# A change to a kernel

A Trainium2 kernel in raw Bass for eight cores. Each change is traced through the code before it is run; then its result is given, and at the end why.

## The inputs

From the reference program:

~~~python
D_MODEL = 2048
BATCH = 1
SEQ = 256
DEPTH = 1
MEM_LEN = 256
LRU_WIDTH = 2048
LRU_BLOCKS = 16
LRU_BLOCK_DIM = LRU_WIDTH // LRU_BLOCKS
CONV_WIDTH = 4
LRU_C = 8.0
DIFF_HEADS = 8
DIFF_HEAD_DIM = 128
DIFF_V_DIM = 2 * DIFF_HEAD_DIM
DIFF_QK_WIDTH = DIFF_HEADS * 2 * DIFF_HEAD_DIM
DIFF_WIDTH = DIFF_HEADS * DIFF_V_DIM
ROT_DIM = DIFF_HEAD_DIM // 4
ROPE_THETA = 500000.0
Q_BLOCK = 128
MEM_HEADS = 4
MEM_HEAD_DIM = 384
MEM_WIDTH = MEM_HEADS * MEM_HEAD_DIM
N_BRANCHES = 3
PEER_HEADS = 8
N_KEYS = 128
N_EXPERTS = N_KEYS * N_KEYS
PEER_TOPK = 16
PEER_KEY_DIM = 256
PEER_SUBKEY_DIM = PEER_KEY_DIM // 2
PEER_TOKEN_BLOCK = 128
DEEPNORM_ALPHA = (2 * DEPTH) ** 0.25
DEEPNORM_BETA = (8 * DEPTH) ** -0.25
LN_EPS = 1e-5
IN_SPLITS = (LRU_WIDTH, LRU_WIDTH, DIFF_QK_WIDTH, DIFF_QK_WIDTH, DIFF_WIDTH, MEM_WIDTH, N_BRANCHES * D_MODEL)
IN_WIDTH = sum(IN_SPLITS)
kernel_name = "hybrid_rglru_diffattn_memxattn_peer"
~~~

The reference program's inputs, by name, type and shape, before any split over the cores:

~~~text
x: float32 [1, 256, 2048]
mem: float32 [1, 256, 2048]
positions: int32 [1, 256]
w_in: float32 [1, 2048, 17920]
b_gate: float32 [1, 6144]
conv_w: float32 [1, 4, 2048]
conv_b: float32 [1, 2048]
lru_w_a: float32 [1, 2, 16, 128, 128]
lru_b_a: float32 [1, 2, 2048]
lru_w_i: float32 [1, 2, 16, 128, 128]
lru_b_i: float32 [1, 2, 2048]
lru_lambda: float32 [1, 2, 2048]
diff_lambda: float32 [1, 4, 128]
diff_subln: float32 [1, 256]
w_mem_kv: float32 [1, 2048, 3072]
w_branch_lru: float32 [1, 2048, 2048]
w_branch_diff: float32 [1, 2048, 2048]
w_branch_mem: float32 [1, 1536, 2048]
w_out: float32 [1, 2048, 2048]
ln1_g: float32 [1, 2048]
ln1_b: float32 [1, 2048]
peer_w_q: float32 [1, 2048, 2048]
peer_sub_keys: float32 [1, 8, 2, 128, 128]
peer_u: float32 [1, 16384, 2048]
peer_v: float32 [1, 16384, 2048]
ln2_g: float32 [1, 2048]
ln2_b: float32 [1, 2048]
~~~

## The kernel

This version passes the check below. Parts that the changes do not touch are left out, as marked.

~~~python
import math
from contextlib import ExitStack
import concourse.bass as bass
from concourse import mybir
f32, i32, u32 = mybir.dt.float32, mybir.dt.int32, mybir.dt.uint32
ALU = mybir.AluOpType
ACT = mybir.ActivationFunctionType
AX = mybir.AxisListType
P = 128
CORES = 8
D = 2048
TOK = 256
OWN = TOK // CORES
KT = D // P
KQ = 4
WIDE = 512
UNIT = KQ * WIDE
MEM = 256
MEM_HEADS, MEM_DIM = 4, 384
MEM_W = MEM_HEADS * MEM_DIM
MB = MEM_W // P
MC = MEM_DIM // P
HEADS, HD = 8, 128
VD = 2 * HD
HJ = 2 * HEADS
ROT, HALF_ROT, THETA = 32, 16, 500000.0
QSCALE, MSCALE = HD ** -0.5, MEM_DIM ** -0.5
LAM_INIT = 0.8 - 0.6 * math.exp(0.0)
ALPHA = 2.0 ** 0.25
EPS = 1e-5
PH, NK, TOPK = 8, 128, 16
HALF_H = PH // 2
REP = P // OWN
GATHERS = OWN * PH * TOPK // P
LOWEST = -3.0e38
COL_GATE, COL_AX, COL_Q, COL_K, COL_V, COL_MQ, COL_G = 0, 2048, 4096, 6144, 8192, 10240, 11776
V_CONV, V_CONVB, V_GATE, V_BA, V_LAM, V_SUB, V_LN, V_DL, V_OWN, V_ALL = 0, 64, 80, 128, 192, 224, 226, 290, 294, 302
PAIRS = 6
RAW = 2 * PAIRS
def groups_of(family, count, chunks=KQ, first=0):
    return [(family, g, j) for g in range(first, first + count) for j in range(chunks)]
# ... lines 42 to 54 left out
    order += [("out", g, j) for j in range(KQ) for g in range(4)] + groups_of("wq", 4)
    return order
ORDER = chunk_order()
NCH = len(ORDER)
AT = {c: m for m, c in enumerate(ORDER)}
BANK_N, BANK_S, BANK_W, BANK_T = (0, 1), (2, 3), (4, 5), (6, 7)
BANK_OUT = BANK_N + BANK_W
def chunk_width(m):
    return MC * WIDE if ORDER[m][0] == "mk" else KQ * MEM_DIM if ORDER[m][0] == "mv" else UNIT
AT_WORD = [0]
for _m in range(0, NCH, 2):
    AT_WORD.append(AT_WORD[-1] + chunk_width(_m) + chunk_width(_m + 1))
def result_groups():
    out, flip = [], 0
    for m, (fam, g, j) in enumerate(ORDER):
        if fam in ("ax", "k"):
            continue
        if fam == "v":
            if j == KQ - 1:
                out += [(fam, 2 * g + hh, m, BANK_N[hh], VD) for hh in range(2)]
                flip = 0
        elif fam == "out":
            if j == KQ - 1:
                out.append((fam, g, m, BANK_OUT[g], WIDE))
                flip = 0
        elif fam == "mk":
            out.append((fam, KQ * g + j, m, BANK_N[1], WIDE))
        elif fam == "q":
            if j == KQ - 1:
                out.append((fam, g, m, BANK_N[0], WIDE))
        elif j == (2 if fam == "mem" else KQ - 1):
            out.append((fam, g, m, BANK_N[flip], MEM_DIM if fam == "mv" else WIDE))
            flip ^= 1
    return out
GROUPS = result_groups()
GROUP_AT = {(fam, g): n for n, (fam, g, *_) in enumerate(GROUPS)}
ENDING = {}
for _n, _g in enumerate(GROUPS):
    ENDING.setdefault(_g[2], []).append(_n)
def before_on_bank(n):
    return max((k for k in range(n) if GROUPS[k][3] == GROUPS[n][3]), default=-1)
AX_AT = [AT["ax", i, 0] for i in range(KT)]
K_AT = [AT["k", i, 0] for i in range(KT)]
MK_END, MV_END, V_END = AT["mk", 3, 3], AT["mv", 3, 3], AT["v", 3, 3]
OUT_END, G_END, K_END = AT["out", 3, 3], AT["g", 11, 3], K_AT[-1]
LRU_DONE = AX_AT[-1] + 9
LAST = NCH + 6
MS = MK_END + 2
ME = MS + KT // 2
PM = ME + 4
DS = K_END + 4
XT = DS + 2
ON = V_END + 3
PICK, XR = (OUT_END + 8, NCH - 1), OUT_END + 9
SECOND, TURN = 2, 7
FIRST = TOPK // 2
CHOSEN = {0: 1, FIRST: 2, GATHERS // 2: 3}
LRU_LOAD = {AX_AT[2 * r] - 2 if r else 0: r for r in range(KT // 2)}
MEM_LOAD, KEY_LOAD = AX_AT[-1] + 10 + RAW, V_END + 1 + RAW
def late(n):
    fam, _, end, _, _ = GROUPS[n]
    if fam == "wq":
        return end, end, end
    if fam == "out":
        return end + 2, min(end + 2, OUT_END), min(end + 3, OUT_END + 2)
    return end + 2, end + 2, end + 3
EVAC, FOLD, TAKE = ({} for _ in range(3))
for _n in range(len(GROUPS)):
    for _table, _m in zip((EVAC, FOLD, TAKE), late(_n)):
        _table.setdefault(_m, []).append(_n)
def layer(nc, t_in, out):
    ctx = ExitStack()
    with ctx:
        def sb(name, shape, dt=f32, stack=ctx):
            return stack.enter_context(nc.sbuf_tensor(name, shape, dt))
        def sem(name):
            return ctx.enter_context(nc.semaphore(name))
        def overlaid(name, kb, *generations):
            made = []
            for gen in generations:
                with ExitStack() as st:
                    made.append([sb(n, s, d, st) for n, s, d in gen])
            sb(name, [P, kb * 256])
            return made
        raw_pair = [sb(f"raw{s}", [P, 2 * UNIT]) for s in range(PAIRS)]
        (xT,), (skT,) = overlaid(
            "held_x", 16,
            [("xT", [P, KT, TOK], f32)],
            [("skT", [P, HJ, NK], f32)])
        (kT,), (left, cand, cand2, hit, tv, ti, best, ci, cab, eb, pk, idx, gw, hdot, gl, smat, bst) = overlaid(
            "held_k", 16,
            [("kT", [P, HJ, TOK], f32)],
            [("left", [P, 2, NK], f32), ("cand", [P, TOPK * TOPK], f32),
             ("cand2", [P, TOPK * TOPK], f32), ("hit", [P, 2, TOPK, TOPK], f32), ("tv", [P, 2, TOPK], f32), ("ti", [P, 2, TOPK], u32),
             ("best", [P, TOPK], f32), ("ci", [P, TOPK], u32), ("cab", [P, 2, TOPK], u32),
             ("eb", [P, TOPK], f32), ("pk", [P, 2, TOPK], f32),
             ("idx", [P, GATHERS], u32), ("gw", [P, GATHERS], f32), ("hdot", [P, GATHERS], f32), ("gl", [P, GATHERS], f32),
             ("smat", [P, 2, OWN], f32), ("bst", [P, 4], f32)])
        (axp, xc, t_r, t_i, dec, dsq, lru_w), (rows_, padq, pmx), (ax, _, xrt), (qp, x1r, gr, br, yr, yn, lnT) = overlaid(
            "held_l", 32,
            [("axp", [P, 2, TOK + 4], f32), ("xc", [P, 2, 2, TOK], f32), ("t_r", [P, 2, 2, TOK], f32),
             ("t_i", [P, 2, 2, TOK], f32), ("dec", [P, 2, 2, TOK], f32), ("dsq", [P, 2, 2, TOK], f32),
             ("lru_w", [P, 2, 8 * P], f32)],
            [("rows_", [P, 2, D], f32), ("padq", [P, KT * P], f32), ("pmx", [P, KT, MEM_HEADS, OWN], f32)],
            [("ax", [P, KT, HEADS, OWN], f32), ("padq_held", [P, KT * P], f32), ("xrt", [P, 2, 2, 2 * P], f32)],
            [("qp", [P, HJ, OWN], f32), ("x1r", [P, WIDE], f32), ("gr", [P, WIDE], f32),
             ("br", [P, WIDE], f32), ("yr", [P, WIDE], f32), ("yn", [P, WIDE], f32), ("lnT", [P, 3, KQ, REP, OWN], f32)])
        hst, sel = t_r, dsq
        (rtmp, posi), (rsh, pm, pmT, mT), (_, ex, atT), (same_tok,) = overlaid(
            "held_c", 8,
            [("rtmp", [ROT, 4, TOK + OWN], f32), ("posi", [ROT, TOK + OWN], i32)],
            [("rsh", [ROT, WIDE], f32), ("pm", [P, MEM], f32), ("pmT", [P, 2, P], f32),
             ("mT", [P, 2, 2 * MEM], f32)],
            [("rsh_held", [ROT, WIDE], f32), ("ex", [P, 2, 2, TOK], f32), ("atT", [P, 2, TOK], f32)],
            [("same_tok", [P, P], f32)])
        vec = sb("vec", [P, V_ALL])
        ident, ones, fold = sb("ident", [P, P]), sb("ones", [P, P]), sb("fold", [P, OWN])
        iota16 = sb("iota16", [P, TOPK])
        sums, lnv = sb("sums", [P, 2]), sb("lnv", [P, 4])
        cosT, sinT = sb("cosT", [ROT, TOK + OWN]), sb("sinT", [ROT, TOK + OWN])
        ifr, ifc, sgn = sb("ifr", [1, ROT]), sb("ifc", [ROT, 1]), sb("sgn", [ROT, 1])
        hb, sp, nsp, spt = sb("hb", [P, 64]), sb("sp", [P, 32]), sb("nsp", [P, 32]), sb("spt", [P, 4, 32])
        lpd, lame, nlam, subs = sb("lpd", [P, 2]), sb("lame", [P, 2]), sb("nlam", [P, 1]), sb("subs", [P, 2])
        xoT = sb("xoT", [P, KT, OWN])
        aT, hown, qT = (sb(n, [P, KT, OWN]) for n in ("aT", "hown", "qT"))
        merged = sb("merged", [P, KT, OWN])
        gates = sb("gates", [P, 3 * KT, OWN])
        quarters_ = sb("quarters_", [P, 3, WIDE])
        mqT = sb("mqT", [P, MB, OWN])
        mt = sb("mt", [P, KQ, OWN])
        mx, nmx, zs, rz = (sb(n, [P, 6]) for n in ("mx", "nmx", "zs", "rz"))
        st32 = sb("st32", [P, HEADS, OWN])
        mean = sb("mean", [P, OWN])
        pre, cen, oT, x1, brm = aT, hown, qT, merged, mqT
        osq = ex[:, 0, :, :].rearrange("p j k -> p (j k)")
        ps = [ctx.enter_context(nc.psum_tensor(f"ps{b}", [P, 512], f32)) for b in range(4)]
        xrep = ctx.enter_context(nc.psum_tensor("ps4", [P, D], f32))
        ps += [xrep[:, b * WIDE:(b + 1) * WIDE] for b in range(4)]
        psS, psW, psT = ([ps[b] for b in bs] for bs in (BANK_S, BANK_W, BANK_T))
        raw_in = [sem(f"raw_in{s}") for s in range(PAIRS)]
        rows_in = [sem(f"rows_in{s}") for s in range(RAW)]
        pe_done = sem("pe_done")
        z_made, folded, taken, wide_read = sem("z_made"), sem("folded"), sem("taken"), sem("wide_read")
        consts, vec_in, xo_in, xall_in, pos_in = (sem(n) for n in ("consts", "vec_in", "xo_in", "xall_in", "pos_in"))
        set_pe, set_dve, set_act, trig = sem("set_pe"), sem("set_dve"), sem("set_act"), sem("trig")
        lru_in, xc_made, lru_mm, gates_read, expd, decays, squared, w_made, rooted, scanned, selected, summed = (
            sem("lru_" + n) for n in ("in", "xc", "mm", "gates_read", "gates_all", "decays", "squared", "w_made", "rooted",
                                      "scanned", "selected", "summed"))
        gelu_made, bra_made, sig_made = sem("gelu_made"), sem("bra_made"), sem("sig_made")
        memr_in, m_tr, mT_made, xt_tr, xt_made = (sem(n) for n in ("memr_in", "m_tr", "mT_made", "xt_tr", "xt_made"))
        m_score, m_max, m_exp, m_prob, m_turned, m_pT, pm_mm, pm_read = (
            sem("m_" + n) for n in ("score", "max", "exp", "prob", "turned", "pT", "pm", "pm_read"))
        pad_zero, q_padded, d_score, d_max, d_exp, d_attn, d_turned, d_atT, ax_mm, ax_read = (
            sem("d_" + n) for n in ("zero", "padded", "score", "max", "exp", "attn", "turned", "atT", "ax", "ax_read"))
        o_sq, o_sum, o_var, o_std, brd_made = (sem("o_" + n) for n in ("sq", "sum", "var", "std", "made"))
        ln_pre, ln_sum, ln_sq, ln_var, ln_std, x1_made, lnT_made, rows_turned, rows_made, y_mean = (
            sem("ln_" + n) for n in ("pre", "sum", "sq", "var", "std", "x1", "T_made", "rows_turned", "rows_made", "y_mean"))
        ranks, sk_in, xr_mm = (sem(n) for n in ("ranks", "sk_in", "xr_mm"))
        key_score, best_made, best_exp, idx_made = (sem(n) for n in ("key_score", "best_made", "best_exp", "idx_made"))
        dot_made, gelu_h, s_made, v_used, out_done = (
            sem(n) for n in ("dot_made", "gelu_h", "s_made", "v_used", "out_done"))
        dve_link = sem("dve_link")
        class Link:
            def __init__(self, eng, s):
                self.eng, self.sem, self.n = eng, s, 0
            def __call__(self, ins):
                ins.then_inc(self.sem, 1)
                self.n += 1
                self.eng.wait_ge(self.sem, self.n)
        def bc(ap, axis, shape):
            return ap.unsqueeze(axis).broadcast_to(shape)
        def rows_of(n):
            return OWN * (MC if GROUPS[n][0] == "mk" else KQ)
        def t_block(n):
            nb = GROUPS[n][4] // P
            return psT[n % 2][:, 0:nb * OWN].rearrange("p (b t) -> p b t", t=OWN)
        rows_order = [("u", 0)] + [r for n in range(GATHERS - 1) for r in (("u", n + 1), ("v", n))] + [("v", GATHERS - 1)]
        row_at = {r: NCH + k for k, r in enumerate(rows_order)}
        arrived = lambda m: (raw_in[m // 2 % PAIRS], 16 * (m // RAW + 1))
        def chunk(m):
            lo = chunk_width(m - 1) if m % 2 else 0
            return raw_pair[m // 2 % PAIRS][:, lo:lo + chunk_width(m)]
        def gathered_rows(m):
            return raw_pair[m // 2 % PAIRS][:, m % 2 * UNIT:(m % 2 + 1) * UNIT]
        gathered = lambda m: (rows_in[m % RAW], 16 * ((m - NCH) // RAW + 1))
        def load(eng, q):
            if q >= PAIRS:
                eng.wait_ge(pe_done, 2 * (q - PAIRS) + 2)
            w = AT_WORD[q + 1] - AT_WORD[q]
            src = t_in["stream"][P * AT_WORD[q]:P * AT_WORD[q + 1]].rearrange("(p c) -> p c", p=P)
            eng.dma_start(raw_pair[q % PAIRS][:, 0:w], src).then_inc(raw_in[q % PAIRS], 16)
        block = ctx.enter_context(nc.Block())
        @block.sync
        def _(sp_):
            sp_.dma_start(xoT[:, :, :], t_in["xoT"]).then_inc(xo_in, 16)
            for m in range(NCH):
                if m == 3:
                    sp_.dma_start(xT[:, :, :], t_in["xT"]).then_inc(xall_in, 16)
                if m in LRU_LOAD:
                    r = LRU_LOAD[m]
                    if r >= 2:
                        sp_.wait_ge(lru_mm, 2 * (r - 1))
                    sp_.dma_start(lru_w[:, r % 2, :], t_in["lru_w"][r]).then_inc(lru_in, 16)
                if m == MEM_LOAD:
                    sp_.wait_ge(summed, KT // 2)
                    sp_.dma_start(rows_[:, :, :].rearrange("p b d -> p (b d)"), t_in["memr"]).then_inc(memr_in, 16)
                if m == KEY_LOAD:
                    sp_.wait_ge(pe_done, V_END + 1)
                    sp_.dma_start(skT[:, :, :], t_in["skT"]).then_inc(sk_in, 16)
                if m % 4 == 1:
                    load(sp_, m // 2)
            sp_.wait_ge(x1_made, 2)
            sp_.dma_start(out, yn[:, :]).then_inc(out_done, 16)
            sp_.wait_ge(out_done, 16)
        @block.gpsimd
        def _(pool):
            for q in range(1, PAIRS, 2):
                load(pool, q)
            pool.memset(ident[:, :], 0.0).then_inc(consts, 1)
            pool.memset(ones[:, :], 1.0).then_inc(consts, 1)
            pool.memset(fold[:, :], 0.0).then_inc(consts, 1)
            pool.memset(axp[:, :, :], 0.0).then_inc(consts, 1)
            pool.memset(sgn[:, :], 1.0).then_inc(consts, 1)
            for j in range(HALF_ROT):
                pool.memset(ifr[0:1, j:ROT:HALF_ROT], float(THETA ** (-j / HALF_ROT))).then_inc(consts, 1)
            n = 5 + HALF_ROT
            pool.wait_ge(consts, n)
            pool.affine_select(out=ident[:, :], in_=ident[:, :], compare_op=ALU.not_equal, fill=1.0, base=0,
                               pattern=[[-1, P]], channel_multiplier=1).then_inc(consts, 1)
            pool.memset(sgn[0:HALF_ROT, :], -1.0).then_inc(consts, 1)
            for q in range(REP):
                pool.wait_ge(consts, n + 2 + q)
                pool.affine_select(out=fold[:, :], in_=fold[:, :], compare_op=ALU.not_equal, fill=1.0, base=-OWN * q,
                                   pattern=[[-1, OWN]], channel_multiplier=1).then_inc(consts, 1)
            def lru_square(r):
                pool.wait_ge(decays, r + 1)
                if r > 0:
                    pool.wait_ge(summed, r)
                pool.tensor_tensor(dsq[:, :, :, :], dec[:, :, :, :], dec[:, :, :, :], ALU.mult).then_inc(squared, 1)
            def lru_select(r):
                pool.wait_ge(scanned, r + 1)
                one_hot = vec[:, V_OWN:V_ALL].unsqueeze(1).unsqueeze(1).broadcast_to([P, 2, OWN, CORES])
                for b in range(2):
                    last = pool.tensor_tensor(sel[:, b, :, :].rearrange("p d (t c) -> p d t c", c=CORES),
                                              hst[:, b, :, :].rearrange("p d (c t) -> p d t c", c=CORES), one_hot, ALU.mult)
                last.then_inc(selected, 1)
            for m in range(NCH):
                if m % 4 == 1 and m > 1 and m // 2 + PAIRS - 1 < NCH // 2:
                    load(pool, m // 2 + PAIRS - 1)
                if m - 5 in AX_AT and AX_AT.index(m - 5) % 2 == 1:
                    lru_square(AX_AT.index(m - 5) // 2)
                if m - 8 in AX_AT and AX_AT.index(m - 8) % 2 == 1:
                    lru_select(AX_AT.index(m - 8) // 2)
                if m == ME + 1:
                    pool.wait_ge(m_score, KT // 2)
                    pool.memset(padq[:, :], 0.0).then_inc(pad_zero, 1)
            pool.iota(iota16[:, :], [[1, TOPK]], base=0, channel_multiplier=0,
                      allow_small_or_imprecise_dtypes=True).then_inc(ranks, 1)
            def free_slot(m):
                if m - RAW < NCH:
                    pool.wait_ge(pe_done, m - RAW + 1)
                else:
                    table, n = rows_order[m - RAW - NCH]
                    pool.wait_ge(dot_made if table == "u" else v_used, n + 1)
            for k, (table, n) in enumerate(rows_order):
                if table == "u" and n in CHOSEN:
                    pool.wait_ge(idx_made, CHOSEN[n])
                m = NCH + k
                free_slot(m)
                pool.indirect_dma_start(out=gathered_rows(m), out_offset=None, in_=t_in[table],
                                        in_offset=bass.IndirectOffsetOnAxis(ap=idx[:, n:n + 1], axis=0),
                                        ).then_inc(rows_in[m % RAW], 16)
        @block.scalar
        def _(act):
            act.dma_start(vec[:, :], t_in["vec"]).then_inc(vec_in, 16)
            act.dma_start(posi[:, :], t_in["pos"].partition_broadcast(ROT)).then_inc(pos_in, 16)
            def evacuate(n):
                fam, _, end, bank, cols = GROUPS[n]
                act.wait_ge(pe_done, end + 1)
                if n >= 3:
                    act.wait_ge(folded, n - 2)
                rows = rows_of(n)
                act.activation(quarters_[0:rows, n % 3, 0:cols], ps[bank][0:rows, 0:cols], ACT.Copy).then_inc(z_made, 1)
            def lru_gates(i):
                r, b = divmod(i, 2)
                act.wait_ge(lru_mm, i + 1)
                if b == 0 and r > 0:
                    act.wait_ge(selected, r)
                for d in range(2):
                    act.activation(t_i[:, b, d, :], psS[d][:, TOK:2 * TOK], ACT.Tanh,
                                   bias=hb[:, i + 32 + KT * d:i + 33 + KT * d], scale=0.5)
                    last = act.activation(t_r[:, b, d, :], psS[d][:, 0:TOK], ACT.Tanh,
                                          bias=hb[:, i + KT * d:i + 1 + KT * d], scale=0.5)
                last.then_inc(gates_read, 1)
            def lru_decays(r):
                act.wait_ge(gates_read, 2 * r + 2)
                if r > 0:
                    act.wait_ge(scanned, r)
                for b in range(2):
                    for d in range(2):
                        c = 2 * r + b + KT * d
                        last = act.activation(dec[:, b, d, :], t_r[:, b, d, :], ACT.Exp, bias=nsp[:, c:c + 1], scale=nsp[:, c:c + 1])
                last.then_inc(decays, 1)
                act.wait_ge(decays, r + 1)
                for b in range(2):
                    for d in range(2):
                        c = 2 * r + b + KT * d
                        last = act.activation(t_r[:, b, d, :], t_r[:, b, d, :], ACT.Tanh, bias=sp[:, c:c + 1], scale=sp[:, c:c + 1])
                last.then_inc(expd, 1)
            def lru_root(r):
                act.wait_ge(w_made, r + 1)
                act.activation(t_r[:, :, :, :], t_r[:, :, :, :], ACT.Sqrt).then_inc(rooted, 1)
            def gate_sigmoid(branch, n):
                act.wait_ge(taken, n + 1)
                g = gates[:, branch * KT:(branch + 1) * KT, :]
                act.activation(g, g, ACT.Sigmoid).then_inc(sig_made, 1)
            def weigh_best(half):
                act.wait_ge(best_made, half + 1)
                act.activation(eb[:, :], best[:, :], ACT.Exp, bias=bst[:, 0:1], accum_out=bst[:, 1:2]).then_inc(best_exp, 1)
            for m in range(LAST):
                if m == 0:
                    act.wait_ge(set_dve, 1)
                    act.activation(spt[:, 1, :], spt[:, 0, :], ACT.Exp, scale=-1.0).then_inc(set_act, 1)
                    act.wait_ge(set_pe, 1)
                    act.activation(lame[:, :], psS[0][:, 0:2], ACT.Exp).then_inc(set_act, 1)
                    act.activation(ifc[:, :], psS[1][0:ROT, 0:1], ACT.Copy).then_inc(set_act, 1)
                if m == 3:
                    act.wait_ge(trig, 1)
                    act.activation(sinT[:, :], rtmp[:, 2, :], ACT.Sin).then_inc(set_act, 1)
                    act.activation(cosT[:, :], rtmp[:, 3, :], ACT.Sin).then_inc(set_act, 1)
                for n in EVAC.get(m, []):
                    evacuate(n)
                if m - 4 in AX_AT:
                    i = AX_AT.index(m - 4)
                    lru_gates(i)
                    if i % 2 == 1:
                        lru_decays(i // 2)
                if m - 6 in AX_AT and AX_AT.index(m - 6) % 2 == 1:
                    lru_root(AX_AT.index(m - 6) // 2)
                if m == LRU_DONE:
                    gate_sigmoid(0, GROUP_AT["g", 3])
                    gate_sigmoid(1, GROUP_AT["g", 7])
                    act.activation(aT[:, :, :], aT[:, :, :], ACT.Gelu).then_inc(gelu_made, 1)
                if m == G_END + 4:
                    gate_sigmoid(2, GROUP_AT["g", 11])
                if MS <= m < ME:
                    t = m - MS
                    act.wait_ge(m_tr, t + 1)
                    if t >= 2:
                        act.wait_ge(m_score, t - 1)
                    act.activation(mT[:, t % 2, :], psS[1][:, :], ACT.Copy).then_inc(mT_made, 1)
                if m == ME + 2:
                    act.wait_ge(m_max, 1)
                    act.activation(pm[:, :], psS[0][:, 0:MEM], ACT.Exp, bias=nmx[:, 0:1], scale=MSCALE,
                                   accum_out=zs[:, 0:1]).then_inc(m_exp, 1)
                if m == ME + 3:
                    act.wait_ge(m_turned, 1)
                    act.activation(pmT[:, :, :].rearrange("p b c -> p (b c)"), psS[1][:, 0:2 * P], ACT.Copy).then_inc(m_pT, 1)
                if PM + 1 <= m <= PM + 4:
                    s = m - PM - 1
                    act.wait_ge(pm_mm, s + 1)
                    act.activation(pmx[:, KQ * s:KQ * s + KQ, :, :],
                                   psS[s % 2][:, :].rearrange("p (k h t) -> p k h t", k=KQ, t=OWN), ACT.Copy).then_inc(pm_read, 1)
                if m == DS + 2:
                    for half in range(2):
                        act.wait_ge(d_max, half + 1)
                        for j in range(2):
                            c = 2 * half + j
                            last = act.activation(ex[:, half, j, :], psS[half][:, j * TOK:(j + 1) * TOK], ACT.Exp,
                                                  bias=nmx[:, c + 1:c + 2], scale=QSCALE, accum_out=zs[:, c + 1:c + 2])
                        last.then_inc(d_exp, 1)
                if m == DS + 3:
                    act.wait_ge(d_turned, 1)
                    act.activation(atT[:, :, :].rearrange("p b c -> p (b c)"), psS[0][:, :], ACT.Copy).then_inc(d_atT, 1)
                if XT + 2 <= m <= XT + 9:
                    s = m - XT - 2
                    act.wait_ge(ax_mm, s + 1)
                    act.activation(ax[:, 2 * s:2 * s + 2, :, :],
                                   psS[s % 2][:, :].rearrange("p (k h t) -> p k h t", k=2, t=OWN), ACT.Copy).then_inc(ax_read, 1)
                if m == ON + 2:
                    act.wait_ge(o_var, 1)
                    act.activation(st32[:, :, :], st32[:, :, :], ACT.Sqrt).then_inc(o_std, 1)
                if m == OUT_END + 2:
                    act.wait_ge(ln_var, 1)
                    act.activation(mean[:, :], mean[:, :], ACT.Sqrt).then_inc(ln_std, 1)
                if m == PICK[0]:
                    weigh_best(0)
            for n in range(GATHERS):
                act.wait_ge(dot_made, n + 1)
                act.activation(gl[:, n:n + 1], hdot[:, n:n + 1], ACT.Gelu).then_inc(gelu_h, 1)
                if n == SECOND:
                    weigh_best(1)
                if n == TURN:
                    act.wait_ge(rows_turned, 1)
                    act.activation(gr[:, :], psS[0][:, :], ACT.Copy)
                    act.activation(br[:, :], psS[1][:, :], ACT.Copy)
                    act.activation(x1r[:, :], ps[BANK_N[1]][:, :], ACT.Copy, scale=ALPHA).then_inc(rows_made, 1)
            act.activation(lnv[:, 1:2], ones[:, 0:1], ACT.Sqrt)
            act.wait_ge(lnT_made, 5)
            act.wait_ge(y_mean, 1)
            act.activation(lnT[:, 0, :, :, :].rearrange("p b c t -> p (b c t)"), yr[:, :], ACT.Square, bias=lnv[:, 0:1],
                           accum_out=sums[:, 1:2]).then_inc(ln_sq, 1)
            act.wait_ge(ln_sum, 4)
            act.activation(lnv[:, 1:2], psS[1][:, 0:1], ACT.Sqrt, scale=1.0 / D, bias=lnv[:, 3:4]).then_inc(ln_std, 1)
        @block.vector
        def _(dve):
            link = Link(dve, dve_link)
            def setup_sums():
                dve.wait_ge(vec_in, 16)
                dve.tensor_scalar(hb[:, :], vec[:, V_BA:V_BA + 64], 0.5, None, ALU.mult)
                dve.tensor_tensor(lpd[:, :], vec[:, V_DL:V_DL + 4:2], vec[:, V_DL + 1:V_DL + 4:2], ALU.mult)
                dve.scalar_tensor_tensor(spt[:, 0, :], vec[:, V_LAM:V_LAM + 32], -1.0, vec[:, V_LAM:V_LAM + 32],
                                         ALU.mult, ALU.max).then_inc(set_dve, 1)
            def setup_softplus():
                dve.wait_ge(set_act, 3)
                s0, e_, r_, s2 = (spt[:, k, :] for k in range(4))
                link(dve.tensor_scalar(r_, e_, 2.0, None, ALU.add))
                link(dve.reciprocal(r_, r_))
                link(dve.tensor_tensor(r_, r_, e_, ALU.mult))
                link(dve.tensor_tensor(s2, r_, r_, ALU.mult))
                link(dve.tensor_scalar(s0, s2, 1.0 / 17, None, ALU.mult))
                for k in (15, 13, 11, 9, 7, 5, 3):
                    link(dve.scalar_tensor_tensor(s0, s0, 1.0 / k, s2, ALU.add, ALU.mult))
                link(dve.scalar_tensor_tensor(s0, s0, 1.0, r_, ALU.add, ALU.mult))
                link(dve.tensor_scalar(e_, vec[:, V_LAM:V_LAM + 32], -1.0, 0.0, ALU.mult, ALU.max))
                link(dve.scalar_tensor_tensor(s0, s0, 2.0, e_, ALU.mult, ALU.add))
                link(dve.tensor_scalar(sp[:, :], s0, 4.0, None, ALU.mult))
                link(dve.tensor_scalar(nsp[:, :], sp[:, :], -1.0, None, ALU.mult))
                link(dve.tensor_tensor(nlam[:, :], lame[:, 1:2], lame[:, 0:1], ALU.subtract))
                link(dve.tensor_scalar(nlam[:, :], nlam[:, :], -LAM_INIT, None, ALU.add))
                dve.tensor_scalar(subs[:, :], vec[:, V_SUB:V_SUB + 2], 1.0 - LAM_INIT, None, ALU.mult).then_inc(set_dve, 1)
            def setup_angles():
                dve.wait_ge(pos_in, 16)
                ang, turns, red, cang = (rtmp[:, k, :] for k in range(4))
                link(dve.tensor_copy(turns, posi[:, :]))
                link(dve.tensor_scalar(ang, turns, ifc[:, 0:1], None, ALU.mult))
                magic = 1.5 * 2.0 ** 23
                link(dve.tensor_scalar(turns, ang, 1.0 / (2 * math.pi), magic, ALU.mult, ALU.add))
                link(dve.tensor_scalar(turns, turns, -magic, None, ALU.add))
                c1 = 6.28125
                c2 = math.floor((2 * math.pi - c1) * 2.0 ** 20) / 2.0 ** 20
                c3 = 2 * math.pi - c1 - c2
                link(dve.scalar_tensor_tensor(red, turns, -c1, ang, ALU.mult, ALU.add))
                link(dve.scalar_tensor_tensor(red, turns, -c2, red, ALU.mult, ALU.add))
                link(dve.scalar_tensor_tensor(red, turns, -c3, red, ALU.mult, ALU.add))
                link(dve.tensor_scalar(red, red, 3.1415925, -3.1415925, ALU.min, ALU.max))
                link(dve.scalar_tensor_tensor(cang, red, -1.0, red, ALU.mult, ALU.min))
                dve.tensor_scalar(cang, cang, math.pi / 2, None, ALU.add).then_inc(trig, 1)
# ... lines 503 to 515 left out
            def lru_weight(r):
                dve.wait_ge(expd, r + 1)
                for b in range(2):
                    dve.scalar_tensor_tensor(t_i[:, b, :, :], t_i[:, b, :, :], 1.0,
                                             bc(xc[:, r % 2, b, :], 1, [P, 2, TOK]), ALU.add, ALU.mult)
                dve.wait_ge(squared, r + 1)
                link(dve.scalar_tensor_tensor(t_r[:, :, :, :], dsq[:, :, :, :], 1.0, t_r[:, :, :, :], ALU.add, ALU.mult))
                dve.sem_inc(w_made, 1)
            def lru_scan(r):
                dve.wait_ge(rooted, r + 1)
                link(dve.scalar_tensor_tensor(t_i[:, :, :, :], t_r[:, :, :, :], 0.5, t_i[:, :, :, :], ALU.mult, ALU.mult))
                for b in range(2):
                    dve.tensor_tensor_scan(hst[:, b, 0, :], dec[:, b, 0, :], t_i[:, b, 0, :], 0.0, ALU.mult, ALU.add)
                    last = dve.tensor_tensor_scan(hst[:, b, 1, ::-1], dec[:, b, 1, ::-1], t_i[:, b, 1, ::-1], 0.0, ALU.mult, ALU.add)
                last.then_inc(scanned, 1)
            def lru_own(r):
                dve.wait_ge(selected, r + 1)
                for b in range(2):
                    last = dve.tensor_reduce(hown[:, 2 * r + b, :], sel[:, b, :, :].rearrange("p d (t c) -> p t d c", c=CORES),
                                             AX.XY, ALU.add)
                last.then_inc(summed, 1)
            def rotary(rows4, blocks, width, lo_t):
                shuffled = rsh[:, 0:blocks * width].rearrange("p (b t) -> p b t", t=width)
                cs, sn = (bc(t[:, lo_t:lo_t + width], 1, [ROT, blocks, width]) for t in (cosT, sinT))
                link(dve.stream_shuffle(shuffled, rows4, [(k + HALF_ROT) % ROT for k in range(ROT)]))
                link(dve.tensor_tensor(shuffled, shuffled, sn, ALU.mult))
                link(dve.tensor_tensor(rows4, rows4, cs, ALU.mult))
                link(dve.tensor_tensor(rows4, rows4, shuffled, ALU.add))
            def take_keys(i):
                dve.wait_ge(pe_done, K_AT[i] + 1)
                if i == 0:
                    dve.wait_ge(set_dve, 3)
                dve.tensor_copy(kT[:, i, :], psW[i % 2][:, 0:TOK]).then_inc(wide_read, 1)
                dve.wait_ge(wide_read, KT + i + 1)
                rotary(kT[0:ROT, i:i + 1, :], 1, TOK, 0)
# ... lines 551 to 603 left out
            def top16(src, v, i, rest):
                link(dve.max(v[:, 0:8], src))
                link(dve.match_replace(rest, v[:, 0:8], src, LOWEST))
                link(dve.max(v[:, 8:16], rest))
                dve.max_index(i[:, 0:8], v[:, 0:8], src)
                link(dve.max_index(i[:, 8:16], v[:, 8:16], rest))
# ... lines 610 to 664 left out
            for m in range(LAST):
# ... lines 666 to 679 left out
                for lag, stage in ((5, lru_weight), (7, lru_scan), (8, lru_own)):
                    if m - lag in AX_AT and AX_AT.index(m - lag) % 2 == 1:
                        stage(AX_AT.index(m - lag) // 2)
                if m == LRU_DONE:
# ... lines 684 to 746 left out
            def second_norm_rows():
                for k in range(2):
                    of = vec[:, V_LN + (2 + k) * KT:V_LN + (3 + k) * KT].rearrange("p (c b) -> p b c", c=REP)
                    dve.tensor_copy(lnT[:, k, :, :, :], of.unsqueeze(3).broadcast_to([P, KQ, REP, OWN])).then_inc(lnT_made, 1)
                dve.tensor_copy(lnT[:, 2, :, :, :], x1[:, :, :].rearrange("p (c b) t -> p b c t", c=REP)).then_inc(lnT_made, 1)
                dve.memset(lnv[:, 3:4], EPS).then_inc(lnT_made, 1)
                dve.tensor_copy(same_tok[:, :].rearrange("p (c t) -> p c t", c=REP), bc(fold[:, :], 1, [P, REP, OWN])).then_inc(lnT_made, 1)
            def weigh(n):
                dve.wait_ge(gelu_h, n + 1)
                if n >= 2:
                    dve.wait_ge(v_used, n - 1)
                dve.tensor_scalar(smat[:, n % 2, :], fold[:, :], gl[:, n:n + 1], gw[:, n:n + 1], ALU.mult, ALU.mult).then_inc(s_made, 1)
# ... lines 759 to 781 left out
        def _(pe):
            def wide(m, w):
                if w >= 2:
                    pe.wait_ge(wide_read, w - 1)
                weights = chunk(m).rearrange("p (k c) -> p k c", c=P)
                for k in range(KT):
                    last = pe.matmul(psW[w % 2][:, 0:TOK], weights[:, k, :], xT[:, k, :], start=k == 0, stop=k == KT - 1)
                last.then_inc(pe_done, 1)
            def stationary(fam, g, j, k):
                if fam == "mk":
                    return mqT[:, MC * g + k, :]
                if fam == "mv":
                    return pmx[:, KQ * j + k, g, :]
                if fam == "v":
                    return ax[:, KQ * j + k, g, :]
                of = {"lru": aT, "mem": brm, "diff": oT, "out": merged, "wq": x1}
                return of.get(fam, xoT)[:, KQ * j + k, :]
            def narrow(m):
# ... lines 800 to 806 left out
                if first:
                    for e in ((n, n + 1) if fam == "v" else (n,)):
                        if before_on_bank(e) >= 0:
                            pe.wait_ge(z_made, before_on_bank(e) + 1)
                    if fam == "out" and g >= 2:
                        pe.wait_ge(wide_read, 2 * KT)
                parts = [(n + hh, slice(VD * hh, VD * (hh + 1)), 2 * g + hh) for hh in range(2)] if fam == "v" else [(n, slice(0, cols), g)]
# ... lines 814 to 818 left out
            def fold_turn(n):
                pe.wait_ge(z_made, n + 1)
                if n >= 2:
                    pe.wait_ge(taken, n - 1)
                nb = GROUPS[n][4] // P
                for b in range(nb):
                    last = pe.matmul(psT[n % 2][:, b * OWN:(b + 1) * OWN], quarters_[0:rows_of(n), n % 3, b * P:(b + 1) * P],
                                     fold[0:rows_of(n), :],
                                     start=True, stop=True)
                last.then_inc(folded, 1)
            def lru_products(i):
                r, b = divmod(i, 2)
                pe.wait_ge(xc_made, i + 1)
                pe.wait_ge(lru_in, 16 * (r + 1))
                if i > 0:
                    pe.wait_ge(gates_read, i)
# ... lines 835 to 841 left out
            def spread_tokens(s):
                for k in range(KQ * s, KQ * s + KQ):
                    for i in range(REP):
                        last = pe.matmul(xrep[OWN * i:OWN * (i + 1), k * P:(k + 1) * P], x1[:, k, :], ident[:, :], start=True, stop=True)
                last.then_inc(xr_mm, 1)
# ... lines 847 to 854 left out
            for m in range(LAST):
                if m < NCH:
                    fam, g, j = ORDER[m]
                    if ORDER[m] in ready:
# ... lines 859 to 965 left out
            def turn_rows():
                pe.wait_ge(idx_made, 3)
                pe.wait_ge(lnT_made, 5)
                for k, bank in enumerate((psS[0], psS[1], ps[BANK_N[1]])):
                    for b in range(KQ):
                        last = pe.transpose(bank[:, b * P:(b + 1) * P], lnT[:, k, b, :, :].rearrange("p c t -> p (c t)"), ident[:, :])
                last.then_inc(rows_turned, 1)
# ... lines 973 to 986 left out
def kernel(**inputs):
# ... lines 988 to 993 left out
    def blocks(w):
        return np.ascontiguousarray(w.reshape(KT, P, -1, P).transpose(2, 1, 0, 3)).reshape(-1, 1, P, UNIT)
    def quarters(w, cols=WIDE, blocks_=KQ):
        rows = w.shape[0] // P // blocks_
        v = w.reshape(rows, blocks_, P, w.shape[1] // cols, cols).transpose(3, 0, 2, 1, 4)
        return np.ascontiguousarray(v).reshape(-1, rows, P, blocks_ * cols)
    def turned(a):
        return np.ascontiguousarray(a.T.reshape(-1, P, a.shape[0]).transpose(1, 0, 2))
    def rows2(a):
        return np.ascontiguousarray(a.reshape(2, P, D).transpose(1, 0, 2)).reshape(P, 2 * D)
    def col(name):
        return np.asarray(inputs[name])[0].reshape(-1, P).T
# ... lines 1006 to 1023 left out
    stream = []
    for q in range(NCH // 2):
        pair = [weights["w_" + ORDER[m][0]][ORDER[m][1], ORDER[m][2]] for m in (2 * q, 2 * q + 1)]
        stream.append(np.concatenate(pair, axis=1).reshape(-1))
# ... lines 1028 to 1041 left out
    t_in = {name: nc.dram_tensor("in_" + name, a.shape, mybir.dt.from_np(a.dtype), kind="ExternalInput").ap() for name, a in maps[0].items()}
    maps = [{"in_" + name: a for name, a in core.items()} for core in maps]
    out = nc.dram_tensor("out_x", (P, WIDE), f32, kind="ExternalOutput").ap()
# ... lines 1045 to 1049 left out
~~~

## The check

Each version is built for the chip and then run in the instruction-level simulator with its race detector on. The run must end, and the outputs must be finite and agree with the reference within bounds. A version can fail by a data race, a semaphore race, a deadlock, NaN or inf, wrong values, a read of memory that it has not written, or a refusal by the build. The simulator fills memory that was never written with NaN and refuses most reads of bytes that still belong to an earlier tile.

## Change 1, to the kernel above

~~~diff
--- before.py
+++ after.py
@@ -261,14 +261,12 @@
                 if m == KEY_LOAD:
                     sp_.wait_ge(pe_done, V_END + 1)
                     sp_.dma_start(skT[:, :, :], t_in["skT"]).then_inc(sk_in, 16)
-                if m % 4 == 1:
-                    load(sp_, m // 2)
             sp_.wait_ge(x1_made, 2)
             sp_.dma_start(out, yn[:, :]).then_inc(out_done, 16)
             sp_.wait_ge(out_done, 16)
         @block.gpsimd
         def _(pool):
-            for q in range(1, PAIRS, 2):
+            for q in range(PAIRS):
                 load(pool, q)
             pool.memset(ident[:, :], 0.0).then_inc(consts, 1)
             pool.memset(ones[:, :], 1.0).then_inc(consts, 1)
@@ -299,7 +297,7 @@
                                               hst[:, b, :, :].rearrange("p d (c t) -> p d t c", c=CORES), one_hot, ALU.mult)
                 last.then_inc(selected, 1)
             for m in range(NCH):
-                if m % 4 == 1 and m > 1 and m // 2 + PAIRS - 1 < NCH // 2:
+                if m % 2 == 1 and m > 1 and m // 2 + PAIRS - 1 < NCH // 2:
                     load(pool, m // 2 + PAIRS - 1)
                 if m - 5 in AX_AT and AX_AT.index(m - 5) % 2 == 1:
                     lru_square(AX_AT.index(m - 5) // 2)
~~~

### Trace

1. The diff, hunk by hunk.
 - Hunk 1 removes `if m % 4 == 1: load(sp_, m // 2)` from sync. Sync issued pairs q = 0, 2, 4, ... and in doing so waited on `pe_done`.
 - Hunk 2 changes Pool's initial loads from q = 1, 3, 5 to q = 0..5.
 - Hunk 3 changes Pool's test from `m % 4 == 1` to `m % 2 == 1`. Touched: `raw_pair`, `raw_in`, and the pacing of both queues. Shapes, PSUM and tensor sizes are untouched.

2. Is each pair loaded exactly once? The prologue gives 0..5. In the loop m=3 gives q=1+5=6, m=5 gives 7, m=7 gives 8, and a middle trip m=101 gives 55. The last satisfies m//2+5 = NCH//2-1. No gap and no repeat, so the streams are complete.

3. Can a slot be overwritten early? `load` waits `pe_done >= 2*(q-PAIRS)+2`. For q=6 that is 2, so chunks 0 and 1 of pair 0 are consumed. For q=7 it is 4. For q=55 it is 100, so chunks 98 and 99 of pair 49 are consumed, and 49%6 = 55%6 = 1. The reuse wait went along with the moved call.

4. Can `raw_in` be met by the wrong increments? Pair q+6 is issued only after PE used pair q, which takes its arrival wait of 16*(m//RAW+1). One DMA per slot semaphore is in flight, as the Trainium skill's DMA page asks. Six SWDGE loads on six semaphores need no mutual order.

5. Can Pool now deadlock, since even pairs also sit behind its LRU work? At odd m it first waits `pe_done >= m-1`, meaning chunks through m-2, and then has loaded chunks through m+10.
 - `lru_square` at AX+5 waits `decays`, made by ACT at step AX+4. Chunks beyond AX+5 are already loaded, so ACT and PE can reach it.
 - `lru_select` at AX+8 waits `scanned` from DVE at AX+7; the chunks on hand reach about AX+17.
 - `memset(padq)` at ME+1 waits `m_score`, with chunks through about ME+10 on hand.

6. The other direction: does chunk m-2 need Pool work that now stands behind the added wait at m%4==3? Before `lru_square` at AX+5, the strongest wait covers chunks through AX+3 at most. DVE blocks on `squared` only at its step AX+5. Before `lru_select` at AX+8, chunks through AX+6 are needed; ACT needs that selection at the next pair's `lru_gates`, at next AX+4. An evacuation in that same ACT step comes before the gates, and the PE groups that need later evacuations come later. The PE loop body is partly left out, but the printed lags give no cycle.

7. Sync has lost its pacing. Which writes relied on it? `xoT`, `xT` and `lru_w` r=0, 1 are first writes. `lru_w` r=2 waits `lru_mm >= 2`, and r=7 waits `lru_mm >= 12`, the products of r=5, the previous user of slot 1. The slots are closed.

8. Could `lru_in >= 16` be met by a mix of r=0 and r=1? Both can be in flight, and the Trainium skill warns of shared semaphores. Was this ordered before? The old wait at step m' was `pe_done >= m'-11`. For it to order r=1 after PE's use of r=0, the `ax` chunks would have to lie about nine apart; `chunk_order` is left out. The explicit waits admit the same overlap: load r waits only for products r-2, while r-1 may be in flight. All are on one sync queue, at most two outstanding, before and after. This remains a risk: the skill page gives no FIFO completion.

9. `rows_` at `MEM_LOAD` is 16384 bytes, over `axp`, `xc`, `t_r`, `t_i` and part of `dec`. It keeps `wait_ge(summed, KT // 2)`. `lru_own(7)` follows `selected`, which follows `scanned`; the gates and products precede those. Every reader is behind 8, so the removed pace protected no bytes.

10. `skT` over `xT` keeps `wait_ge(pe_done, V_END + 1)`. The old last wait before it was at most (V_END+12)-11 = V_END+1, so it is subsumed. The `v` products use `ax`, made from `xT` earlier, so its readers precede. The store keeps `x1_made >= 2`.

11. Gathers: `free_slot` waits `pe_done >= m-RAW+1`, after PE consumed the load in that slot. Same queue or not, that load has landed. Closed.

12. Legality: Pool already issues this same DMA form, without cast or transpose; no operand is new.

13. Weighing: nothing certain fails. The riskiest access is Pool's load into the even slots, closed by `eng.wait_ge(pe_done, 2 * (q - PAIRS) + 2)`. The residual doubt is the closer overlap on `lru_in` and left-out PE stages. A pass is forecast.

Verdict before the run: it passes the check (chance of passing: 86 in 100).

### Result

The version failed with a semaphore race.

~~~text
SemaphoreRace: PE (I-2510) waits for semaphore $132 lru_in >= 32, which can be met by SP (I-55) (incremented it to 32) and also by SP (I-57) (incremented it to 48): on hardware the wait may pass after either.
~~~

## Trying a fix

Step 8 already found this: SP I-55 is load r=1 (`lru_in` to 32), SP I-57 load r=2 (to 48), and PE I-2510 waits for r=1. Load r must therefore be ordered after load r-1's increment, r=1 after r=0 included.

~~~diff
--- before.py
+++ after.py
@@ -253,4 +253,6 @@
                 if m in LRU_LOAD:
                     r = LRU_LOAD[m]
+                    if r >= 1:
+                        sp_.wait_ge(lru_in, 16 * r)
                     if r >= 2:
                         sp_.wait_ge(lru_mm, 2 * (r - 1))
~~~

Before load r, sync waits for `lru_in >= 16 * r`, which only loads 0 to r-1 can supply. Every later increment is then ordered after those that PE's wait counts, so the mix is gone. The added wait needs only DMAs already issued, so it closes no cycle, and it takes no memory or semaphore. The remaining risk is a second fault from the lost pacing or Pool's new waits, hidden behind left-out lines. Chance of passing: 88 in 100.

The patched version passed the check.

The pass confirms that the added wait removes the reported race and that the sync-queue pacing otherwise was not needed for this check; the patched version was not run on a chip. It cures the fault but gives up the overlap of successive `lru_w` loads. "Load r must therefore be ordered after load r-1's increment" is too strong: ordering it after PE's wait, or one semaphore per slot, would also do.

## Why change 1 failed

A later increment is safe when it is ordered after the wait, or after the increments that the wait counted. After the change load r=2 had neither order against PE's wait for 32: its only wait is `lru_mm >= 2`, the products of r=0. The removed `load(sp_, m // 2)` held sync until `pe_done >= m - 11`; whether that gave either order rests on the left-out chunk order. By the Trainium skill's DMA page, a chip could pass PE's wait with `lru_w` slot 1 partly unlanded; not run.

The trace in hindsight. Step 8 went wrong. It cited the shared-semaphore warning, then called the overlap the same "before and after" and filed it as a risk. That equality was assumed. After the change `lru_mm >= 2` before load r=2, set beside PE's wait for 32, shows neither order. The step opened with r=0 and r=1, though its general sentence about load r and r-1 covers r=1 and r=2 as well. Why the message does not name the wait for 16 is not settled.

Step 7's "slots are closed" covers overwriting only, not arrival. Step 13 ranked the overlap as mere doubt, and the run of the patched version shows nothing else failing in the check.

Step 2 holds. Families `g`, `mk`, `mv`, `v`, `out`, `ax`, `k` and `wq` alone give 48 + 7 × 16 = 160 chunks, so q=55 is a middle trip, as the step says, and the bound `m // 2 + PAIRS - 1 < NCH // 2` gives full coverage.

To carry over. When a change removes a paced call from a queue that also issues other DMAs, check each remaining semaphore there. If load r+1 is ordered neither after load r has landed nor after its waiter has passed, a shared cumulative count does not by itself identify load r.
